# A change to a kernel

A Trainium2 kernel in Tile for eight cores. Each change is traced through the code before it is run; then its result is given, and at the end why.

## The inputs

From the reference program:

~~~python
D_MODEL = 2048
BATCH = 1
SEQ = 512
DEPTH = 1
GRID_W = 64
CTX_LEN = 256
HEAD_DIM = 128
A_Q_HEADS = 6
A_KV_HEADS = 2
B_Q_HEADS = 6
B_KV_HEADS = 2
CONV_CH = D_MODEL - (A_Q_HEADS + B_Q_HEADS) * HEAD_DIM
CONV_WIDTH = 3
WINDOW = 128
Q_BLOCK = 128
ROPE_BASE = 10000.0
ROPE_PAIRS = HEAD_DIM // 4
NORM_EPS = 1e-6
NEG_INF = -1e30
ATTN_SCALE = HEAD_DIM ** -0.5
FFN_HIDDEN = ((8 * D_MODEL + 3 * 256 - 1) // (3 * 256)) * 256
KV_W_A = A_KV_HEADS * HEAD_DIM
KV_W_B = B_KV_HEADS * HEAD_DIM
OFF_AK = 0
OFF_AV = OFF_AK + KV_W_A
OFF_BK = OFF_AV + KV_W_A
OFF_BV = OFF_BK + KV_W_B
KV_COLS = OFF_BV + KV_W_B
OFF_AQ = KV_COLS
OFF_BQ = OFF_AQ + A_Q_HEADS * HEAD_DIM
OFF_CONV = OFF_BQ + B_Q_HEADS * HEAD_DIM
IN_COLS = OFF_CONV + 3 * CONV_CH
N_MOD = 6
kernel_name = "hybrid_parallel_groups_dit_block"
_drawn_inputs = setup_float32
def setup_float32(seed: int = 0) -> dict:
    key = jax.random.key(0)
    ks = jax.random.split(key, 20)
    f32 = jnp.float32
    D, F, L = D_MODEL, FFN_HIDDEN, DEPTH
    def nrm(k, shape, scale):
        return jax.random.normal(k, shape, f32) * scale
    return {
        "x": nrm(ks[0], (BATCH, SEQ, D), 1.0),
        "c": nrm(ks[1], (BATCH, D), 1.0),
        "ctx": nrm(ks[2], (BATCH, CTX_LEN, D), 1.0),
        "c_ctx": nrm(ks[3], (D,), 1.0),
        "w_ada": nrm(ks[4], (L, D, N_MOD * D), D ** -0.5),
        "b_ada": nrm(ks[5], (L, N_MOD * D), 0.01),
        "g_mix_pre": 1.0 + nrm(ks[6], (L, D), 0.02),
        "g_mix_post": 1.0 + nrm(ks[7], (L, D), 0.02),
        "g_ffn_pre": 1.0 + nrm(ks[8], (L, D), 0.02),
        "g_ffn_post": 1.0 + nrm(ks[9], (L, D), 0.02),
        "w_in": nrm(ks[10], (L, D, IN_COLS), D ** -0.5),
        "q_norm": 1.0 + nrm(ks[11], (L, HEAD_DIM), 0.02),
        "k_norm": 1.0 + nrm(ks[12], (L, HEAD_DIM), 0.02),
        "sink": nrm(ks[13], (L, B_Q_HEADS), 1.0),
        "conv_w": nrm(ks[14], (L, CONV_WIDTH, CONV_CH), CONV_WIDTH ** -0.5),
        "w_out": nrm(ks[15], (L, D, D), D ** -0.5),
        "w_gate": nrm(ks[16], (L, D, F), D ** -0.5),
        "w_up": nrm(ks[17], (L, D, F), D ** -0.5),
        "w_down": nrm(ks[18], (L, F, D), F ** -0.5),
    }
def setup_float32(seed=0):
    import zlib
    import numpy as np
    out = dict(_drawn_inputs(seed))
    spreads = {}
    factors = {'b_ada': 3.278,
     'g_mix_pre': 3.392,
     'g_mix_post': 4.75,
     'g_ffn_pre': 4.723,
     'g_ffn_post': 58.927,
     'q_norm': 35.022,
     'k_norm': 102.883,
     'sink': 8.0}
    for name, (base, spread) in spreads.items():
        noise = np.random.default_rng([zlib.crc32(name.encode()), seed]).standard_normal(out[name].shape)
        drawn = base * np.exp(spread * noise) if base else spread * noise
        out[name] = __import__('jax').numpy.asarray(drawn.astype(out[name].dtype))
    for name, factor in factors.items():
        out[name] = (out[name] * factor).astype(out[name].dtype)
    return out
def setup_inputs():
    return {k: jnp.asarray(v).astype(jnp.bfloat16) for k, v in setup_float32(0).items()}
~~~

## The kernel

This version passes the check below.

~~~python
import numpy as np
import concourse.bass as bass
from concourse import mybir
F32, BF = mybir.dt.float32, mybir.dt.bfloat16
ACT = mybir.ActivationFunctionType
ALU = mybir.AluOpType
AX = mybir.AxisListType
C8 = ("core_a", "core_b", "hbm")
GROUPS = [list(range(8))]
EPS = 1e-6
SCALE = 128 ** -0.5
D = 2048
def input_shard_spec():
    return {
        "ctx": (None, "hbm", None),
        "g_mix_post": (None, C8),
        "g_ffn_pre": (None, C8),
        "g_ffn_post": (None, C8),
        "w_out": (None, None, C8),
        "w_gate": (None, None, ("core_a", "core_b")),
        "w_up": (None, None, ("core_a", "core_b")),
        "w_down": (None, None, C8),
    }
def rope_table():
    pos = np.arange(512)
    inv = np.power(np.float32(10000.0), -np.arange(32, dtype=np.float32) / np.float32(32)).astype(np.float32)
    ang = np.stack([pos // 64, pos % 64], axis=1).astype(np.float32)[:, :, None] * inv
    cos, sin = np.cos(ang), np.sin(ang)
    c = np.concatenate([cos, cos], axis=-1).reshape(512, 128)
    s = np.concatenate([-sin, sin], axis=-1).reshape(512, 128)
    both = np.stack([c, s], axis=1).reshape(2, 2, 128, 2, 128)
    return np.ascontiguousarray(both.transpose(0, 2, 1, 3, 4).reshape(256, 512)).astype(np.float32)
def mask_table(np_bf16):
    out = np.zeros((4, 128, 2, 2, 384), np.float32)
    i = np.arange(128)[:, None]
    for h in range(2):
        for qb in range(2):
            q = h * 256 + qb * 128 + i
            for hh in range(2):
                k = hh * 256 + np.arange(256)[None]
                out[2 + h, :, qb, hh, :256] = np.where(np.abs(q - k) <= 128, 0.0, -1e30)
    return out.reshape(512, 1536).astype(np_bf16)
def flag_table():
    out = np.zeros((8, 8), np.float32)
    for r in range(8):
        a = 1.0 if r < 4 else 0.0
        h = float(r & 1)
        out[r] = [a, 1.0 - a, h, 1.0 - h, a * -1e30, 0, 0, 0]
    return out
def kernel(tc, ins, outs):
    nc = tc.nc
    V, S, P, T = nc.vector, nc.scalar, nc.gpsimd, nc.tensor
    np_bf16 = mybir.dt.np(BF) if hasattr(mybir.dt, "np") else __import__("ml_dtypes").bfloat16
    rope_d = nc.inline_tensor(rope_table(), name="ropetab")
    mask_d = nc.inline_tensor(mask_table(np_bf16), name="masktab")
    flag_d = nc.inline_tensor(flag_table(), name="flagtab")
    ident_d = nc.inline_tensor(np.eye(128, dtype=np.float32), name="identtab")
    out = outs[0]
    pid = nc.partition_id()
    grp = pid // 2
    h = pid % 2
    typ = pid // 4
    class Group:
        def __init__(self, outs, n):
            self.cm = tc.collective(replica_groups=GROUPS, shared_outs=outs, sems=n)
            self.cc = self.cm.__enter__()
            self.i = 0
        def send(self, dst, src):
            f = " ".join("abcd"[: len(src.shape) - 1])
            sem = self.cc.sems[self.i]
            self.i += 1
            inc = self.cc.remote_dma_broadcast_einops(dst, src, remote_sem=sem, repeat=f"R p {f} -> S p R {f}")
            self.cc.wait_inc(sem, inc, acquire=[dst])
        def close(self):
            self.cm.__exit__(None, None, None)
    def opool(**k):
        cm = tc.sbuf_pool(bufs=1, **k)
        return cm, cm.__enter__()
    ms_cm = tc.manual_schedule()
    ms_cm.__enter__()
    p0_cm, p0 = opool(name="p0", side="left")
    a2_cm, a2 = opool(name="a2", side="left")
    a1_cm, a1 = opool(name="a1", side="right")
    ps_cm = tc.psum_pool(name="ps", bufs=1)
    ps = ps_cm.__enter__()
    def big(shape, dt=F32, name="big"):
        return ps.tile(shape, dt, tag="big", bufs=2, name=name)
    def acc(shape, dt=F32, name="acc"):
        return ps.tile(shape, dt, tag="acc", bufs=4, name=name)
    dma, adma = nc.sync.dma_start, nc.scalar.dma_start
    def gate(load, by):
        dep = mybir.DependencyInfo(mybir.DependencyClass.Sync, mybir.DependencyReason.DATA)
        tc.add_manual_dep(load.ins, by.ins.name, dep, reason="pace")
    wrm = p0.tile([128, 256], BF, name="wrm")
    P.memset(wrm[:], 0.0)
    def warm(n):
        w_ = acc([128, 256], name="warm")
        for _ in range(2 * n):
            T.matmul(w_[:], lhsT=wrm[:, 0:128], rhs=wrm[:], start=True, stop=True)
    modall = p0.tile([128, 8, 8], F32, name="modall")
    kvall = a2.tile([128, 8, 768], BF, name="kvall")
    sall = [p0.tile([128, 8, 8], F32, name=f"sall{q}") for q in range(2)]
    h2all = [p0.tile([128, 8, 512], BF, name=f"h2all{q}") for q in range(2)]
    g0 = Group([modall[:], kvall[:]], 2)
    row = lambda ap: ap.rearrange("(k p) -> k p", p=128)
    vr = p0.tile([32, 128], BF, name="vr")
    adma(out=vr[0:16], in_=row(ins["c"][0]))
    adma(out=vr[16:32], in_=row(ins["c_ctx"][:]))
    idf = p0.tile([128, 128], F32, name="idf")
    adma(out=idf[:], in_=ident_d[:])
    xt = [a1.tile([128, 2048], BF, tag="x", bufs=3, name=f"x{t}") for t in range(2)]
    def load_x(t):
        src = ins["ctx"][0] if t == 2 else ins["x"][0][bass.ds(h * 256 + t * 128, 128), :]
        for q in range(2):
            dma(out=xt[t][:, q * 1024 : q * 1024 + 1024], in_=src[:, q * 1024 : q * 1024 + 1024])
    load_x(0)
    adav = ins["w_ada"][0].rearrange("(k p) n -> p k n", p=128)
    def load_ada(c, step=4):
        t = a2.tile([128, 16, 256], BF, tag="ada", bufs=2, name=f"ada{c}")
        for k in range(0, 16, step):
            dma(out=t[:, k : k + step], in_=adav[:, k : k + step, bass.ds(pid * 256 + c * 2048, 256)])
        return t
    ada = {0: load_ada(0)}
    load_x(1)
    vr2 = p0.tile([53, 128], BF, name="vr2")
    bflat = ins["b_ada"][0].rearrange("(c n) -> c n", c=6)
    pd = nc.gpsimd.dma_start
    dma(out=vr2[0:16], in_=row(ins["g_mix_pre"][0]))
    for j in range(2):
        dma(out=vr2[32 + 6 * j : 38 + 6 * j], in_=bflat[:, bass.ds(pid * 256 + j * 128, 128)])
    dma(out=vr2[16:32], in_=ins["x"][0].rearrange("t (k p) -> t k p", p=128)[bass.ds(256 - h, 1), :, :].rearrange("o k p -> (o k) p"))
    for i, nm in enumerate(("g_mix_post", "g_ffn_pre", "g_ffn_post")):
        pd(out=vr2[44 + 2 * i : 46 + 2 * i], in_=row(ins[nm][0]))
    pd(out=vr2[50:53], in_=ins["conv_w"][0][:, bass.ds(grp * 128, 128)])
    ada[1] = load_ada(1)
    xt.append(a1.tile([128, 2048], BF, tag="x", bufs=3, name="x2"))
    load_x(2)
    nrm = a2.tile([128, 2, 128], BF, name="nrm")
    dma(out=nrm[:, 0, :], in_=ins["q_norm"][0].partition_broadcast(128))
    dma(out=nrm[:, 1, :], in_=ins["k_norm"][0].partition_broadcast(128))
    flg = p0.tile([128, 8], F32, name="flg")
    dma(out=flg[:], in_=flag_d[bass.ds(pid, 1), :].partition_broadcast(128).rearrange("p o f -> p (o f)"))
    FA, FB, FH, FL, NEGA = (flg[:, i : i + 1] for i in range(5))
    rope = a2.tile([128, 2, 2, 128], F32, name="rope")
    winv = ins["w_in"][0].rearrange("(k p) n -> p k n", p=128)
    wkv = a2.tile([128, 16, 256], BF, tag="w8", name="wkv")
    koff = typ * 512 + (grp % 2) * 128
    for k in range(0, 16, 2):
        for i in range(2):
            if (k, i) == (8, 0):
                dma(out=rope[:].rearrange("p a b c -> p (a b c)"), in_=rope_d[bass.ds(h * 128, 128), :])
            dma(out=wkv[:, k : k + 2, i * 128 : i * 128 + 128], in_=winv[:, k : k + 2, bass.ds(koff + 256 * i, 128)])
    snk = a2.tile([128, 3], BF, name="snk")
    dma(out=snk[:], in_=ins["sink"][:, bass.ds((grp % 2) * 3, 3)].partition_broadcast(128).rearrange("p o f -> p (o f)"))
    wq = a2.tile([128, 16, 384], BF, tag="w12", name="wq")
    for k in range(0, 16, 2):
        dma(out=wq[:, k : k + 2], in_=winv[:, k : k + 2, bass.ds(grp * 384 + 1024, 384)])
    xres = p0.tile([128, 2, 2, 256], BF, name="xres")
    for qb in range(2):
        for hh in range(2):
            r_ = hh * 256 + qb * 128
            dma(out=xres[:, qb, hh, :], in_=ins["x"][0][r_ : r_ + 128, bass.ds(pid * 256, 256)])
    msk = a2.tile([128, 2, 2, 384], BF, name="msk")
    dma(out=msk[:].rearrange("p a b c -> p (a b c)"), in_=mask_d[bass.ds((typ * 2 + h) * 128, 128), :])
    nhalf = p0.tile([128, 16], F32, name="nhalf")
    V.memset(nhalf[:], -0.5)
    ones = p0.tile([128, 128], F32, name="ones")
    V.memset(ones[:], 1.0)
    idb = p0.tile([128, 128], BF, name="idb")
    V.tensor_copy(idb[:], idf[:])
    def rsqrt_mean(dst, ssq, n, width):
        V.tensor_scalar(dst, ssq, 1.0 / n, EPS, op0=ALU.mult, op1=ALU.add)
        P.tensor_tensor(dst, dst, nhalf[:, 0:width], op=ALU.pow)
    warm(8)
    vps = acc([128, 32], BF, name="vps")
    T.transpose(vps[:], vr[:], idb[0:32, 0:32])
    vt = p0.tile([128, 32], F32, name="vt")
    V.tensor_copy(vt[:], vps[:])
    th = p0.tile([128, 32], F32, name="th")
    S.activation(th[:], vt[:], ACT.Tanh, scale=0.5)
    V.scalar_tensor_tensor(th[:], th[:], 1.0, vt[:], op0=ALU.add, op1=ALU.mult)
    sc = p0.tile([128, 16, 2], BF, name="sc")
    V.tensor_scalar_mul(sc[:].rearrange("p k v -> p v k"), th[:].rearrange("p (v k) -> p v k", v=2), 0.5)
    xT = a1.tile([128, 16, 256], F32, name="xT")
    hT = a2.tile([128, 16, 386], BF, name="hT")
    junk = hT[:].rearrange("p a b -> p (a b)")[:, 0:2048]
    dhl = {}
    def x_ssq(t):
        ssq = a1.tile([128, 1], F32, name=f"ssq{t}")
        S.activation(junk, xt[t][:], ACT.Square, accum_out=ssq[:])
        dhl[t] = ssq
    def x_rstd(t):
        rs = a1.tile([128, 1], F32, name=f"rs{t}")
        rsqrt_mean(rs[:], dhl[t][:], D, 1)
        dhl[t] = rs
    def x_diag(t):
        rs = dhl[t]
        rh = a1.tile([128, 1], BF, name=f"rh{t}")
        V.tensor_copy(rh[:], rs[:])
        rl = a1.tile([128, 1], F32, name=f"rl{t}")
        V.tensor_sub(rl[:], rs[:], rh[:])
        dh = a1.tile([128, 128], BF, name=f"dh{t}")
        V.tensor_scalar_mul(dh[:], idf[:], rs[:])
        dl = a1.tile([128, 128], BF, name=f"dl{t}")
        V.tensor_scalar_mul(dl[:], idf[:], rl[:])
        dhl[t] = (dh, dl)
    def x_transpose(t):
        dh, dl = dhl[t]
        tps = []
        for q in range(4):
            tp = acc([128, 4, 128], name="tp")
            for kk in range(4):
                k = q * 4 + kk
                T.matmul(tp[:, kk, :], lhsT=xt[t][:, k * 128 : (k + 1) * 128], rhs=dh[:], start=True, stop=False)
                T.matmul(tp[:, kk, :], lhsT=xt[t][:, k * 128 : (k + 1) * 128], rhs=dl[:], start=False, stop=True)
            tps.append(tp)
        return tps
    def x_copy(t, tps, on_act, qs=range(4)):
        for q in qs:
            dst = xT[:, q * 4 : q * 4 + 4, t * 128 : (t + 1) * 128]
            src = tps[q][:]
            if q in on_act:
                S.copy(dst, src)
            else:
                V.tensor_copy(dst, src)
    mp = big([128, 4, 2], name="mp")
    def mod_mm(ps_, i, c, j, v, pad=False):
        for k in range(16):
            if pad and k % 4 == 0:
                warm(2)
            T.matmul(ps_[:, i, 0:v], lhsT=ada[c][:, k, j * 128 : (j + 1) * 128], rhs=sc[:, k, 0:v], start=(k == 0), stop=(k == 15))
    x_ssq(0)
    x_rstd(0)
    x_diag(0)
    mod_mm(mp, 0, 0, 0, 2, True)
    mod_mm(mp, 1, 0, 1, 2)
    tps0 = x_transpose(0)
    x_ssq(1)
    x_rstd(1)
    x_copy(0, tps0, (1, 3))
    x_diag(1)
    vps2 = acc([128, 53], BF, name="vps2")
    T.transpose(vps2[:], vr2[:], idb[0:53, 0:53])
    v2 = p0.tile([128, 53], F32, name="v2")
    V.tensor_copy(v2[:], vps2[:])
    gpre, xh = v2[:, 0:16], v2[:, 16:32]
    bad = v2[:, 32:44].rearrange("p (j c) -> p c j", j=2)
    mod_mm(mp, 2, 1, 0, 2, True)
    mod_mm(mp, 3, 1, 1, 2)
    mod = p0.tile([128, 2, 2, 2], F32, name="mod")
    for c in range(2):
        V.tensor_tensor(mod[:, c].rearrange("p v j -> p j v"), mp[:, 2 * c : 2 * c + 2, :], bad[:, c, :].unsqueeze(2).to_broadcast([128, 2, 2]), op=ALU.add)
    g0.send(modall[:], mod[:].rearrange("p a b c -> p (a b c)"))
    tps1 = x_transpose(1)
    x_ssq(2)
    x_copy(1, tps1, (1, 3), (0,))
    x_rstd(2)
    x_copy(1, tps1, (1, 3), (1, 2, 3))
    x_diag(2)
    tps2 = x_transpose(2)
    nw = a2.tile([128, 2, 128], F32, name="nw")
    P.tensor_scalar(nw[:], nrm[:], FA, FB, op0=ALU.mult, op1=ALU.add)
    cw = a2.tile([128, 2, 2, 128], F32, name="cw")
    sw = a2.tile([128, 2, 2, 128], F32, name="sw")
    def rope_table_of(w):
        for t in range(2):
            P.tensor_tensor(cw[:, w, t, :], rope[:, t, 0, :], nw[:, w, :], op=ALU.mult)
            for q in range(2):
                o4 = lambda ap, hf: ap.rearrange("p (a f e) -> p a f e", a=2, f=2)[:, :, hf, :]
                P.tensor_tensor(o4(sw[:, w, t, :], q), o4(rope[:, t, 1, :], q), o4(nw[:, w, :], 1 - q), op=ALU.mult)
    hj = a1.tile([128, 16], F32, name="hj")
    hs = a1.tile([128, 1], F32, name="hs")
    V.tensor_tensor_reduce(out=hj[:], in0=xh, in1=xh, scale=1.0, scalar=0.0, op0=ALU.mult, op1=ALU.add, accum_out=hs[:])
    hps = big([128, 1], name="hps")
    T.matmul(hps[:], lhsT=ones[:], rhs=hs[:], start=True, stop=True)
    s1 = p0.tile([128, 2, 16], F32, name="s1")
    for v in range(2):
        V.scalar_tensor_tensor(s1[:, v, :].rearrange("p (r j) -> p r j", j=2), modall[:, :, 4 + 2 * v : 6 + 2 * v], 1.0, gpre.rearrange("p (r j) -> p r j", j=2), op0=ALU.add, op1=ALU.mult)
    sh1 = lambda v, k: modall[:, k // 2, 2 * v + k % 2 : 2 * v + k % 2 + 1]
    def h_own(k):
        args = dict(scalar1=s1[:, 0, k : k + 1], scalar2=sh1(0, k), op0=ALU.mult, op1=ALU.add)
        if k in (2, 5, 8, 10, 13):
            S.activation(hT[:, k, 0:256], xT[:, k, 0:256], ACT.Identity, scale=s1[:, 0, k : k + 1], bias=sh1(0, k))
        elif k in (12, 14, 15):
            P.tensor_scalar(hT[:, k, 0:256], xT[:, k, 0:256], **args)
        else:
            V.tensor_scalar(hT[:, k, 0:256], xT[:, k, 0:256], **args)
    for k in range(16):
        h_own(k)
    for k in (0, 4, 1, 5, 2, 6, 3, 7, 8, 12, 9, 13, 10, 14, 11, 15):
        src = tps2[k // 4][:, k % 4, :]
        if k // 4 in (1, 3):
            S.activation(hT[:, k, 257:385], src, ACT.Identity, scale=s1[:, 1, k : k + 1], bias=sh1(1, k))
        else:
            V.tensor_scalar(hT[:, k, 257:385], src, s1[:, 1, k : k + 1], sh1(1, k), op0=ALU.mult, op1=ALU.add)
    rope_table_of(1)
    hr = a1.tile([128, 1], F32, name="hr")
    rsqrt_mean(hr[:], hps[:], D, 1)
    xhn = a1.tile([128, 16], F32, name="xhn")
    V.scalar_tensor_tensor(xhn[:], xh, hr[:], s1[:, 0, :], op0=ALU.mult, op1=ALU.mult)
    V.tensor_tensor(hT[:, :, 256].rearrange("p (r j) -> p r j", j=2), xhn[:].rearrange("p (r j) -> p r j", j=2), modall[:, :, 0:2], op=ALU.add)
    a1_cm.__exit__(None, None, None)
    o_cm, op = opool(name="o", side="right", reuse_waits="tile")
    cols = [slice(0, 128), slice(128, 256), slice(257, 385)]
    def qk_post(psum, nh, w, t, dst, defer=False):
        sq = op.tile([128, 128], BF, tag="sqj", bufs=1, name="sqj")
        ss = a2.tile([128, 3], F32, tag="qss", bufs=3, name="qss")
        for i in range(nh):
            S.activation(sq[:], psum[:, i, :], ACT.Square, accum_out=ss[:, i : i + 1])
        t1 = op.tile([128, 3, 128], F32, tag="t1", bufs=2, name="t1")
        rsqrt_mean(ss[:, 0:nh], ss[:, 0:nh], 128, nh)
        if t == 2:
            V.tensor_tensor(t1[:, 0:nh, :], psum, nw[:, w, :].unsqueeze(1).to_broadcast([128, nh, 128]), op=ALU.mult)
        else:
            t2 = op.tile([128, 3, 128], F32, tag="t2", bufs=1, name="t2")
            V.tensor_tensor(t1[:, 0:nh, :], psum, cw[:, w, t, :].unsqueeze(1).to_broadcast([128, nh, 128]), op=ALU.mult)
            f = lambda ap, hf: ap.rearrange("p n (a f e) -> p n a f e", a=2, f=2)[:, :, :, hf, :]
            for q in range(2):
                swv = sw[:, w, t, :].rearrange("p (a f e) -> p a f e", a=2, f=2)[:, :, q, :]
                if nh == 1:
                    V.tensor_tensor(f(t2[:, 0:1, :], q)[:, 0], f(psum, 1 - q)[:, 0], swv, op=ALU.mult)
                else:
                    V.tensor_tensor(f(t2[:, 0:nh, :], q), f(psum, 1 - q), swv.unsqueeze(1).to_broadcast([128, nh, 2, 32]), op=ALU.mult)
            V.tensor_tensor(t1[:, 0:nh, :], t1[:, 0:nh, :], t2[:, 0:nh, :], op=ALU.add)
        V.tensor_scalar(ss[:, 0:nh], ss[:, 0:nh], FA, FB, op0=ALU.mult, op1=ALU.add)
        def scale():
            for i in range(nh):
                S.activation(dst[:, i, :], t1[:, i, :], ACT.Copy, scale=ss[:, i : i + 1])
        if defer:
            return scale
        scale()
    kvm = a2.tile([128, 768], BF, name="kvm")
    kva = big([128, 2, 512], name="kva")
    kvc = big([128, 2, 512], name="kvc")[:, 0, 0:256]
    for k in range(16):
        for t in range(2):
            T.matmul(kva[:, t, 0:256], lhsT=hT[:, k, cols[t]], rhs=wkv[:, k, :], start=(k == 0), stop=(k == 15))
    for k in range(16):
        T.matmul(kvc, lhsT=hT[:, k, cols[2]], rhs=wkv[:, k, :], start=(k == 0), stop=(k == 15))
    sq = op.tile([128, 128], BF, tag="sqj", bufs=1, name="sqj")
    ss = a2.tile([128, 3], F32, tag="qss", bufs=3, name="qss")
    t1 = op.tile([128, 3, 128], F32, tag="t1", bufs=2, name="t1")
    t2 = op.tile([128, 2, 128], F32, tag="t2", bufs=1, name="t2")
    kn = a2.tile([128, 3, 128], BF, name="kn")
    f4 = lambda ap, hf: ap.rearrange("p n (a f e) -> p n a f e", a=2, f=2)[:, :, :, hf, :]
    for t in range(2):
        S.activation(sq[:], kva[:, t, 0:128], ACT.Square, accum_out=ss[:, t : t + 1])
    rsqrt_mean(ss[:, 0:2], ss[:, 0:2], 128, 2)
    V.tensor_tensor(t1[:, 0:2, :], kva[:, :, 0:128], cw[:, 1], op=ALU.mult)
    V.tensor_tensor(f4(t2[:], 0), f4(kva[:, :, 0:128], 1), f4(sw[:, 1], 0), op=ALU.mult)
    V.tensor_tensor(f4(t2[:], 1), f4(kva[:, :, 0:128], 0), f4(sw[:, 1], 1), op=ALU.mult)
    V.tensor_tensor(t1[:, 0:2, :], t1[:, 0:2, :], t2[:], op=ALU.add)
    V.tensor_scalar(ss[:, 0:2], ss[:, 0:2], FA, FB, op0=ALU.mult, op1=ALU.add)
    S.copy(kvm[:, 384:640].rearrange("p (t n) -> p t n", t=2), kva[:, :, 128:256])
    S.activation(kn[:, 0, :], t1[:, 0, :], ACT.Copy, scale=ss[:, 0:1])
    V.tensor_scalar_mul(kn[:, 1, :], t1[:, 1, :], ss[:, 1:2])
    S.activation(sq[:], kvc[:, 0:128], ACT.Square, accum_out=ss[:, 2:3])
    rsqrt_mean(ss[:, 2:3], ss[:, 2:3], 128, 1)
    V.tensor_tensor(t1[:, 2, :], kvc[:, 0:128], nw[:, 1, :], op=ALU.mult)
    V.tensor_scalar(ss[:, 2:3], ss[:, 2:3], FA, FB, op0=ALU.mult, op1=ALU.add)
    V.tensor_scalar_mul(kn[:, 2, :], t1[:, 2, :], ss[:, 2:3])
    S.copy(kvm[:, 640:768], kvc[:, 128:256])
    def k_out():
        ktp = acc([128, 3, 128], BF, name="ktp")
        for t in range(3):
            T.transpose(ktp[:, t, :], kn[:, t, :], idb[:])
        return V.tensor_copy(kvm[:, 0:384], ktp[:].rearrange("p a b -> p (a b)"))
    qT = a2.tile([128, 2, 3, 128], BF, name="qT")
    def q_mm(t, k0, k1, qp):
        for k in range(k0, k1):
            T.matmul(qp[:].rearrange("p a b -> p (a b)"), lhsT=hT[:, k, cols[t]], rhs=wq[:, k, :], start=(k == 0), stop=(k == 15))
    def q_post(t, qp):
        qn = a2.tile([128, 3, 128], BF, tag="qn", bufs=2, name="qn")
        qk_post(qp[:], 3, 0, t, qn)
        return qn
    def q_out(t, qn):
        qtp = acc([128, 3, 128], BF, name="qtp")
        for i in range(3):
            T.transpose(qtp[:, i, :], qn[:, i, :], idb[:])
        V.tensor_copy(qT[:, t], qtp[:])
    qp0 = acc([128, 3, 128], name="qp")
    q_mm(0, 0, 8, qp0)
    kv_done = k_out()
    g0.send(kvall[:], kvm[:])
    g0.close()
    wc = op.tile([128, 3, 16, 128], BF, name="wc")
    for i in (2, 0, 1):
        for k in range(0, 16, 2):
            ld = dma(out=wc[:, i, k : k + 2], in_=winv[:, k : k + 2, bass.ds(grp * 128 + (2560 + 512 * i), 128)])
    ada[2] = load_ada(2, 2)
    wout = a2.tile([128, 16, 256], BF, tag="w8", name="wout")
    for k in range(0, 16, 2):
        dma(out=wout[:, k : k + 2], in_=ins["w_out"][0].rearrange("(k p) n -> p k n", p=128)[:, k : k + 2])
    ada[3] = load_ada(3, 2)
    wg = p0.tile([128, 16, 768], BF, name="wg")
    wu = p0.tile([128, 16, 768], BF, name="wu")
    def load_wgu(c0, n, src0, ks):
        lds = []
        for k in ks:
            for nm, t_ in (("w_gate", wg), ("w_up", wu)):
                st_ = ks.step
                lds.append(dma(out=t_[:, k : k + st_, c0 : c0 + n], in_=ins[nm][0].rearrange("(k p) n -> p k n", p=128)[:, k : k + st_, bass.ds(src0, n)]))
        return lds
    load_wgu(0, 256, h * 640, range(0, 10, 2))
    ada[4] = load_ada(4, 2)
    load_wgu(0, 256, h * 640, range(10, 16, 2))
    load_wgu(256, 384, h * 640 + 256, range(0, 8, 1))
    rope_table_of(0)
    q_mm(0, 8, 16, qp0)
    qp1 = acc([128, 3, 128], name="qp")
    q_mm(1, 0, 16, qp1)
    qn0 = q_post(0, qp0)
    sinkraw = a2.tile([128, 3], F32, name="sinkraw")
    P.tensor_scalar_mul(sinkraw[:], snk[:], 1.0 / SCALE)
    P.tensor_scalar(sinkraw[:], sinkraw[:], FB, NEGA, op0=ALU.mult, op1=ALU.add)
    evo = [op.tile([128, 8, 512], BF, name=f"evo{q}") for q in range(2)]
    g1 = Group([t[:] for t in (*evo, *sall, *h2all)], 6)
    st = [p0.tile([128, 2, 4], F32, name=f"st{q}") for q in range(2)]
    jk = [p0.tile([128, 256], BF, name=f"jk{i}") for i in range(2)]
    om = [op.tile([128, 4, 128], BF, name=f"om{qb}") for qb in range(2)]
    val = op.tile([128, 257], F32, name="val")
    zz = op.tile([128, 258], F32, name="zz")
    cy = op.tile([128, 256], F32, name="cy")
    def conv(i, k0, k1, cp):
        for k in range(k0, k1):
            T.matmul(cp, lhsT=wc[:, i, k, :], rhs=hT[:, k, 0:257], start=(k == 0), stop=(k == 15))
    def conv_taps():
        V.scalar_tensor_tensor(cy[:], zz[:, 1:257], v2[:, 51:52], cy[:], op0=ALU.mult, op1=ALU.add)
        V.scalar_tensor_tensor(cy[:], zz[:, 2:258], v2[:, 52:53], cy[:], op0=ALU.mult, op1=ALU.add)
    def conv_post(i, cp):
        if i == 2:
            S.copy(val[:], cp)
        elif i == 0:
            V.tensor_tensor(zz[:, 1:257], cp[:, 0:256], val[:, 0:256], op=ALU.mult)
            V.scalar_tensor_tensor(zz[:, 0:1], cp[:, 256:257], FH, val[:, 256:257], op0=ALU.mult, op1=ALU.mult)
            V.scalar_tensor_tensor(zz[:, 257:258], cp[:, 256:257], FL, val[:, 256:257], op0=ALU.mult, op1=ALU.mult)
        else:
            for qb in range(2):
                V.tensor_tensor(om[qb][:, 3, :], cp[:, qb * 128 : (qb + 1) * 128], cy[:, qb * 128 : (qb + 1) * 128], op=ALU.mult)
    q_out(0, qn0)
    qn1 = a2.tile([128, 3, 128], BF, tag="qn", bufs=2, name="qn")
    q1_scale = qk_post(qp1[:], 3, 0, 1, qn1, defer=True)
    cpv = big([128, 2, 512], name="cpv")[:, 0, 0:257]
    conv(2, 0, 16, cpv)
    conv_post(2, cpv)
    for qb in range(2):
        for hh in range(2):
            S.activation(jk[0][:], xres[:, qb, hh, :], ACT.Square, accum_out=st[qb][:, hh, 3:4])
    kvp = a2.tile([128, 2, 768], BF, name="kvp")
    V.tensor_copy(kvp[:, :, 0:384], kvall[:, bass.ds(grp * 2, 2), 0:384])
    S.copy(kvp[:, :, 384:768], kvall[:, bass.ds(grp * 2, 2), 384:768])
    md = p0.tile([128, 4, 2], F32, name="md")
    U = [dict() for _ in range(6)]
    at = a2.tile([128, 3077], F32, tag="w12", name="at")
    for i in range(3):
        P.tensor_copy(at[:, i * 769 + 768 : i * 769 + 769], sinkraw[:, i : i + 1])
    pts = [op.tile([128, 6, 3, 128], BF, tag="pt", bufs=2, name="pt") for _ in range(2)]
    def at_s(u):
        qb, i = divmod(u, 3)
        sp = big([128, 2, 512], name="sp")
        for hh in range(2):
            T.matmul(sp[:, hh, 0:384], lhsT=qT[:, qb, i, :], rhs=kvp[:, hh, 0:384], start=True, stop=True)
        U[u]["sp"] = sp
    def at_max(u):
        qb, i = divmod(u, 3)
        sm = at[:, i * 769 : i * 769 + 768]
        mx = a2.tile([128, 1], F32, tag="mx", bufs=3, name="mx")
        V.tensor_tensor_reduce(out=sm.rearrange("p (a b) -> p a b", a=2), in0=U[u]["sp"][:, :, 0:384], in1=msk[:, qb], scale=1.0, scalar=sinkraw[:, i : i + 1], op0=ALU.add, op1=ALU.max, accum_out=mx[:])
        ng = a2.tile([128, 1], F32, tag="ng", bufs=3, name="ng")
        V.tensor_scalar_mul(ng[:], mx[:], -SCALE)
        U[u]["ng"] = ng
    def at_exp(u):
        i = u % 3
        o = 2307 + (u % 2) * 385
        pr = at[:, o : o + 385].bitcast(BF)
        ls = a2.tile([128, 1], F32, tag="ls", bufs=3, name="ls")
        S.activation(pr[:, 0:769], at[:, i * 769 : i * 769 + 769], ACT.Exp, scale=SCALE, bias=U[u]["ng"][:], accum_out=ls[:])
        U[u].update(pr=pr, ls=ls)
    def at_norm(u):
        ls = U[u]["ls"]
        V.reciprocal(ls[:], ls[:])
        dg = op.tile([128, 128], BF, tag="dgs", bufs=2, name="dgs")
        S.activation(dg[:], idf[:], ACT.Copy, scale=ls[:])
        U[u]["dg"] = dg
    def at_t(u):
        pr, dg = U[u]["pr"], U[u]["dg"]
        pa = acc([128, 3, 128], name="pa")
        pb = acc([128, 3, 128], name="pb")
        for kt in range(6):
            dst = pa[:, kt, :] if kt < 3 else pb[:, kt - 3, :]
            T.matmul(dst, lhsT=pr[:, kt * 128 : kt * 128 + 128], rhs=dg[:], start=True, stop=True)
        U[u].update(pa=pa, pb=pb)
    def at_copy(u):
        qb, i = divmod(u, 3)
        V.tensor_copy(pts[qb][:, 0:3, i, :], U[u]["pa"][:])
        S.copy(pts[qb][:, 3:6, i, :], U[u]["pb"][:])
    def at_pv(qb):
        o_ = acc([128, 3, 128], name="o_")
        for kt in range(6):
            hh, j = kt // 3, kt % 3
            T.matmul(o_[:].rearrange("p a b -> p (a b)"), lhsT=kvp[:, hh, 384 + j * 128 : 512 + j * 128], rhs=pts[qb][:, kt].rearrange("p a b -> p (a b)"), start=(kt == 0), stop=(kt == 5))
        return o_
    def at_send(qb, o_):
        V.tensor_copy(om[qb][:, 0:3, :], o_[:])
        g1.send(evo[qb][:], om[qb][:].rearrange("p a b -> p (a b)"))
    def row_bcast(c, name):
        gp = acc([128, 256], name="gp")
        for j in range(2):
            dg = p0.tile([128, 128], F32, tag="dg", bufs=2, name="dg")
            V.tensor_scalar_mul(dg[:], idf[:], md[:, c, j : j + 1])
            T.matmul(gp[:, j * 128 : (j + 1) * 128], lhsT=ones[:], rhs=dg[:], start=True, stop=True)
        g_ = p0.tile([128, 256], F32, name=name)
        S.copy(g_[:], gp[:])
        return g_
    at_s(0)
    at_s(1)
    at_max(0)
    at_exp(0)
    for u in range(6):
        if u == 0:
            cpg = acc([128, 257], name="cpg")
            conv(0, 0, 8, cpg[:])
        if u == 2:
            cpp = acc([128, 257], name="cpp")
            conv(1, 0, 8, cpp[:])
        if u < 4:
            at_s(u + 2)
        if u == 3:
            at_copy(2)
            o0 = at_pv(0)
        if u == 4:
            mp2 = acc([128, 2, 2], name="mp2")
            mod_mm(mp2, 0, 2, 0, 1)
            mod_mm(mp2, 1, 2, 1, 1)
        if u < 5:
            at_max(u + 1)
        if u == 1:
            conv_post(0, cpg)
        at_norm(u)
        if u < 5:
            at_exp(u + 1)
        if u == 3:
            conv_post(1, cpp)
        at_t(u)
        if u == 0:
            conv(0, 8, 16, cpg[:])
            q1_scale()
            q_out(1, qn1)
        if u == 1:
            S.activation(cy[:], zz[:, 0:256], ACT.Copy, scale=v2[:, 50:51])
        if u == 2:
            conv(1, 8, 16, cpp[:])
        if u in (1, 2, 4, 5):
            at_copy(u - 1)
        if u == 2:
            conv_taps()
        if u == 3:
            at_send(0, o0)
        if u == 4:
            V.tensor_tensor(md[:, 0, :], mp2[:, :, 0], bad[:, 2, :], op=ALU.add)
            V.tensor_tensor(md[:, 0, :], md[:, 0, :], v2[:, 44:46], op=ALU.mult)
            gtb0 = row_bcast(0, "gtb0")
    at_copy(5)
    at_send(1, at_pv(1))
    NB = {}
    us = [[p0.tile([128, 256], F32, name=f"u{q}{hh}") for hh in range(2)] for q in range(2)]
    def op_mm(qb):
        ys = []
        for hh in range(2):
            y = acc([128, 256], name="y")
            n = 0
            for g in range(4):
                for j in range(4):
                    kt = 3 * g + j if j < 3 else 12 + g
                    T.matmul(y[:], lhsT=evo[qb][:, 2 * g + hh, j * 128 : (j + 1) * 128], rhs=wout[:, kt, :], start=(n == 0), stop=(n == 15))
                    n += 1
            ys.append(y)
        return ys
    def op_post(qb, ys):
        for hh in range(2):
            y = ys[hh]
            u = us[qb][hh]
            S.activation(jk[0][:], y[:], ACT.Square, accum_out=st[qb][:, hh, 0:1])
            V.tensor_tensor(u[:], y[:], gtb0[:], op=ALU.mult)
            V.tensor_tensor_reduce(out=jk[1][:], in0=xres[:, qb, hh, :], in1=u[:], scale=1.0, scalar=0.0, op0=ALU.mult, op1=ALU.add, accum_out=st[qb][:, hh, 1:2])
            S.activation(jk[0][:], u[:], ACT.Square, accum_out=st[qb][:, hh, 2:3])
        g1.send(sall[qb][:], st[qb][:].rearrange("p a b -> p (a b)"))
    h2m = [p0.tile([128, 2, 256], BF, name=f"h2m{q}") for q in range(2)]
    def norm2(qb):
        sr = p0.tile([128, 2, 4], F32, name=f"sr{qb}")
        V.tensor_reduce(out=sr[:].rearrange("p a b -> p (a b)"), in_=sall[qb][:].rearrange("p r s -> p s r"), axis=AX.X, op=ALU.add)
        r1 = p0.tile([128, 2], F32, name=f"r1{qb}")
        rsqrt_mean(r1[:], sr[:, :, 0], D, 2)
        r2 = p0.tile([128, 2], F32, name=f"r2{qb}")
        V.tensor_tensor(r2[:], sr[:, :, 2], r1[:], op=ALU.mult)
        V.scalar_tensor_tensor(r2[:], sr[:, :, 1], 2.0, r2[:], op0=ALU.mult, op1=ALU.add)
        V.tensor_tensor(r2[:], r2[:], r1[:], op=ALU.mult)
        V.tensor_tensor(r2[:], r2[:], sr[:, :, 3], op=ALU.add)
        rsqrt_mean(r2[:], r2[:], D, 2)
        xn = []
        for hh in range(2):
            u = us[qb][hh]
            V.scalar_tensor_tensor(u[:], u[:], r1[:, hh : hh + 1], xres[:, qb, hh, :], op0=ALU.mult, op1=ALU.add)
        for hh in range(2):
            u = us[qb][hh]
            x2n = p0.tile([128, 256], BF, tag="x2n", bufs=2, name="x2n")
            if hh == 0:
                S.activation(x2n[:], u[:], ACT.Copy, scale=r2[:, hh : hh + 1])
            else:
                V.tensor_scalar_mul(x2n[:], u[:], r2[:, hh : hh + 1])
            xn.append(x2n)
        return xn
    def h2_out(qb, xn):
        for hh in range(2):
            tp = acc([128, 2, 128], BF, name="tp2")
            for j in range(2):
                T.transpose(tp[:, j, :], xn[hh][:, j * 128 : (j + 1) * 128], idb[:])
            for j in range(2):
                dst = h2m[qb][:, j, hh * 128 : (hh + 1) * 128]
                if hh == 0:
                    S.activation(dst, tp[:, j, :], ACT.Identity, scale=md[:, 2, j : j + 1], bias=md[:, 1, j : j + 1])
                else:
                    last = V.tensor_scalar(dst, tp[:, j, :], md[:, 2, j : j + 1], md[:, 1, j : j + 1], op0=ALU.mult, op1=ALU.add)
        g1.send(h2all[qb][:], h2m[qb][:].rearrange("p a b -> p (a b)"))
        return last
    warm(3)
    op_post(0, op_mm(0))
    mp3 = big([128, 4, 2], name="mp3")
    for c in (3, 4):
        for j in range(2):
            mod_mm(mp3, 2 * (c - 3) + j, c, j, 1)
    V.tensor_tensor(md[:, 1:3, :], mp3[:, :, 0].rearrange("p (c j) -> p c j", j=2), bad[:, 3:5, :], op=ALU.add)
    V.scalar_tensor_tensor(md[:, 2, :], md[:, 2, :], 1.0, v2[:, 46:48], op0=ALU.add, op1=ALU.mult)
    ys1 = op_mm(1)
    xn0 = norm2(0)
    h2_done = h2_out(0, xn0)
    gate(load_wgu(256, 384, h * 640 + 256, range(8, 16, 2))[0], h2_done)
    op_post(1, ys1)
    xn1 = norm2(1)
    o_cm.__exit__(None, None, None)
    a2_cm.__exit__(None, None, None)
    q_cm, q1 = opool(name="q1", side="right", reuse_waits="tile")
    b_cm, b = opool(name="b", side="left", reuse_waits="tile")
    ada[5] = q1.tile([128, 16, 256], BF, name="ada5")
    for k in range(0, 16, 4):
        dma(out=ada[5][:, k : k + 4], in_=adav[:, k : k + 4, bass.ds(pid * 256 + 5 * 2048, 256)])
    for k in range(0, 16, 4):
        for nm, t_ in (("w_gate", wg), ("w_up", wu)):
            dma(out=t_[:, k : k + 4, 640:768], in_=ins[nm][0].rearrange("(k p) n -> p k n", p=128)[:, k : k + 4, 1280:1408])
    wd = b.tile([128, 44, 256], BF, name="wd")
    wdv = ins["w_down"][0].rearrange("(k p) n -> p k n", p=128)
    for i in range(0, 44, 4):
        dma(out=wd[:, i : i + 4, :], in_=wdv[:, i : i + 4, :])
    hall = [b.tile([128, 8, 1408], BF, name=f"hall{q}") for q in range(2)]
    fall = [b.tile([128, 8, 256], BF, name=f"fall{i}") for i in range(4)]
    yall = [b.tile([128, 8, 1], F32, name=f"yall{i}") for i in range(4)]
    hm = [q1.tile([128, 1408], BF, name=f"hm{qb}") for qb in range(2)]
    hsel = q1.tile([128, 8, 2, 128], BF, name="hsel")
    def gu_tile(qb, m):
        ha = h2all[qb][:].rearrange("p r (j t) -> p r j t", j=2)
        n = 256 if m < 5 else 128
        gu = big([128, 2, 512], name="gu")
        for i, w_ in enumerate((wg, wu)):
            for k in range(16):
                rhs = ha[:, k // 2, k % 2, :] if m < 5 else hsel[:, k // 2, k % 2, :]
                T.matmul(gu[:, i, 0:n], lhsT=w_[:, k, m * 128 : (m + 1) * 128], rhs=rhs, start=(k == 0), stop=(k == 15))
        sg = q1.tile([128, 256], F32, tag="sg", bufs=2, name="sg")
        S.activation(sg[:, 0:n], gu[:, 0, 0:n], ACT.Silu)
        V.tensor_tensor(hm[qb][:, m * 256 : m * 256 + n], gu[:, 1, 0:n], sg[:, 0:n], op=ALU.mult)
    def select(qb):
        P.tensor_copy(hsel[:].rearrange("p r j t -> p (r j) t"), h2all[qb][:].rearrange("p r (j t) -> p (r j) t", j=2)[:, :, bass.ds(h * 128, 128)])
    warm(12)
    gu_tile(0, 0)
    h2_out(1, xn1)
    g1.close()
    g2 = Group([t[:] for t in (*hall, *fall, *yall)], 10)
    select(0)
    for m in range(1, 6):
        gu_tile(0, m)
        if m == 3:
            mp4 = acc([128, 2, 2], name="mp4")
            mod_mm(mp4, 0, 5, 0, 1)
            mod_mm(mp4, 1, 5, 1, 1)
            V.tensor_tensor(md[:, 3, :], mp4[:, :, 0], bad[:, 5, :], op=ALU.add)
            V.tensor_tensor(md[:, 3, :], md[:, 3, :], v2[:, 48:50], op=ALU.mult)
        if m == 4:
            gtb1 = row_bcast(3, "gtb1")
    g2.send(hall[0][:], hm[0][:])
    select(1)
    for m in range(6):
        gu_tile(1, m)
    g2.send(hall[1][:], hm[1][:])
    for qb in range(2):
        for hh in range(2):
            i = 2 * qb + hh
            y = acc([128, 256], name="yd")
            n = 0
            for r in range(8):
                for m in range(5):
                    kt = (r // 2) * 11 + (r % 2) * 5 + m
                    T.matmul(y[:], lhsT=hall[qb][:, r, m * 256 + hh * 128 : m * 256 + hh * 128 + 128], rhs=wd[:, kt, :], start=(n == 0), stop=False)
                    n += 1
            for q in range(4):
                n += 1
                T.matmul(y[:], lhsT=hall[qb][:, 2 * q + hh, 1280:1408], rhs=wd[:, q * 11 + 10, :], start=False, stop=(n == 44))
            ym = b.tile([128, 1], F32, tag="ym", bufs=2, name="ym")
            S.activation(jk[0][:], y[:], ACT.Square, accum_out=ym[:])
            g2.send(yall[i][:], ym[:])
            yg = b.tile([128, 256], F32, tag="yg", bufs=2, name="yg")
            V.tensor_tensor(yg[:], y[:], gtb1[:], op=ALU.mult)
            s4 = b.tile([128, 1], F32, tag="s4", bufs=2, name="s4")
            V.tensor_reduce(out=s4[:], in_=yall[i][:, :, 0], axis=AX.X, op=ALU.add)
            rsqrt_mean(s4[:], s4[:], D, 1)
            fm = b.tile([128, 256], BF, tag="fm", bufs=2, name="fm")
            V.scalar_tensor_tensor(fm[:], yg[:], s4[:], us[qb][hh][:], op0=ALU.mult, op1=ALU.add)
            g2.send(fall[i][:], fm[:])
            r_ = hh * 256 + qb * 128
            dma(out=out[0, r_ : r_ + 128, :], in_=fall[i][:].rearrange("p r n -> p (r n)"))
    g2.close()
    ms_cm.__exit__(None, None, None)
    for cm in (b_cm, q_cm, p0_cm, ps_cm):
        cm.__exit__(None, None, None)
~~~

## The check

Each version is built for the chip and then run in the instruction-level simulator with its race detector on. The run must end, and the outputs must be finite and agree with the reference within bounds. A version can fail by a data race, a semaphore race, a deadlock, NaN or inf, wrong values, a read of memory that it has not written, or a refusal by the build. The simulator fills memory that was never written with NaN and refuses most reads of bytes that still belong to an earlier tile. Tile gives a tile its slot at its first write; tiles of one tag take their slots in the order in which the code first writes them, while other ready work may be reordered; a deadlock over slots is found when the kernel is built.

## Change 1, to the kernel above

~~~diff
--- before.py
+++ after.py
@@ -147,9 +147,8 @@
     koff = typ * 512 + (grp % 2) * 128
     for k in range(0, 16, 2):
         for i in range(2):
-            if (k, i) == (8, 0):
-                dma(out=rope[:].rearrange("p a b c -> p (a b c)"), in_=rope_d[bass.ds(h * 128, 128), :])
             dma(out=wkv[:, k : k + 2, i * 128 : i * 128 + 128], in_=winv[:, k : k + 2, bass.ds(koff + 256 * i, 128)])
+    dma(out=rope[:].rearrange("p a b c -> p (a b c)"), in_=rope_d[bass.ds(h * 128, 128), :])
     snk = a2.tile([128, 3], BF, name="snk")
     dma(out=snk[:], in_=ins["sink"][:, bass.ds((grp % 2) * 3, 3)].partition_broadcast(128).rearrange("p o f -> p (o f)"))
     wq = a2.tile([128, 16, 384], BF, tag="w12", name="wq")
@@ -425,8 +424,8 @@
         for k in range(k0, k1):
             T.matmul(cp, lhsT=wc[:, i, k, :], rhs=hT[:, k, 0:257], start=(k == 0), stop=(k == 15))
     def conv_taps():
-        V.scalar_tensor_tensor(cy[:], zz[:, 1:257], v2[:, 51:52], cy[:], op0=ALU.mult, op1=ALU.add)
-        V.scalar_tensor_tensor(cy[:], zz[:, 2:258], v2[:, 52:53], cy[:], op0=ALU.mult, op1=ALU.add)
+        P.scalar_tensor_tensor(cy[:], zz[:, 1:257], v2[:, 51:52], cy[:], op0=ALU.mult, op1=ALU.add)
+        P.scalar_tensor_tensor(cy[:], zz[:, 2:258], v2[:, 52:53], cy[:], op0=ALU.mult, op1=ALU.add)
     def conv_post(i, cp):
         if i == 2:
             S.copy(val[:], cp)
@@ -500,15 +499,19 @@
             hh, j = kt // 3, kt % 3
             T.matmul(o_[:].rearrange("p a b -> p (a b)"), lhsT=kvp[:, hh, 384 + j * 128 : 512 + j * 128], rhs=pts[qb][:, kt].rearrange("p a b -> p (a b)"), start=(kt == 0), stop=(kt == 5))
         return o_
-    def at_send(qb, o_):
-        V.tensor_copy(om[qb][:, 0:3, :], o_[:])
+    def at_send(qb):
         g1.send(evo[qb][:], om[qb][:].rearrange("p a b -> p (a b)"))
-    def row_bcast(c, name):
-        gp = acc([128, 256], name="gp")
+    def row_diag(c):
+        ds = []
         for j in range(2):
             dg = p0.tile([128, 128], F32, tag="dg", bufs=2, name="dg")
             V.tensor_scalar_mul(dg[:], idf[:], md[:, c, j : j + 1])
-            T.matmul(gp[:, j * 128 : (j + 1) * 128], lhsT=ones[:], rhs=dg[:], start=True, stop=True)
+            ds.append(dg)
+        return ds
+    def row_bcast(ds, name):
+        gp = acc([128, 256], name="gp")
+        for j in range(2):
+            T.matmul(gp[:, j * 128 : (j + 1) * 128], lhsT=ones[:], rhs=ds[j][:], start=True, stop=True)
         g_ = p0.tile([128, 256], F32, name=name)
         S.copy(g_[:], gp[:])
         return g_
@@ -523,7 +526,7 @@
         if u == 2:
             cpp = acc([128, 257], name="cpp")
             conv(1, 0, 8, cpp[:])
-        if u < 4:
+        if u < 4 and u != 1:
             at_s(u + 2)
         if u == 3:
             at_copy(2)
@@ -535,33 +538,36 @@
         if u < 5:
             at_max(u + 1)
         if u == 1:
+            q_out(1, qn1)
+            at_s(3)
             conv_post(0, cpg)
         at_norm(u)
         if u < 5:
             at_exp(u + 1)
         if u == 3:
+            V.tensor_copy(om[0][:, 0:3, :], o0[:])
             conv_post(1, cpp)
+            at_send(0)
         at_t(u)
         if u == 0:
             conv(0, 8, 16, cpg[:])
             q1_scale()
-            q_out(1, qn1)
         if u == 1:
             S.activation(cy[:], zz[:, 0:256], ACT.Copy, scale=v2[:, 50:51])
+            conv_taps()
         if u == 2:
             conv(1, 8, 16, cpp[:])
         if u in (1, 2, 4, 5):
             at_copy(u - 1)
-        if u == 2:
-            conv_taps()
-        if u == 3:
-            at_send(0, o0)
-        if u == 4:
-            V.tensor_tensor(md[:, 0, :], mp2[:, :, 0], bad[:, 2, :], op=ALU.add)
-            V.tensor_tensor(md[:, 0, :], md[:, 0, :], v2[:, 44:46], op=ALU.mult)
-            gtb0 = row_bcast(0, "gtb0")
+        if u >= 2:
+            warm(1)
     at_copy(5)
-    at_send(1, at_pv(1))
+    o1 = at_pv(1)
+    V.tensor_copy(om[1][:, 0:3, :], o1[:])
+    at_send(1)
+    V.tensor_tensor(md[:, 0, :], mp2[:, :, 0], bad[:, 2, :], op=ALU.add)
+    V.tensor_tensor(md[:, 0, :], md[:, 0, :], v2[:, 44:46], op=ALU.mult)
+    gtb0 = row_bcast(row_diag(0), "gtb0")
     NB = {}
     us = [[p0.tile([128, 256], F32, name=f"u{q}{hh}") for hh in range(2)] for q in range(2)]
     def op_mm(qb):
@@ -671,11 +677,12 @@
         P.tensor_copy(hsel[:].rearrange("p r j t -> p (r j) t"), h2all[qb][:].rearrange("p r (j t) -> p (r j) t", j=2)[:, :, bass.ds(h * 128, 128)])
     warm(12)
     gu_tile(0, 0)
+    gu_tile(0, 1)
     h2_out(1, xn1)
     g1.close()
     g2 = Group([t[:] for t in (*hall, *fall, *yall)], 10)
     select(0)
-    for m in range(1, 6):
+    for m in range(2, 6):
         gu_tile(0, m)
         if m == 3:
             mp4 = acc([128, 2, 2], name="mp4")
@@ -683,8 +690,9 @@
             mod_mm(mp4, 1, 5, 1, 1)
             V.tensor_tensor(md[:, 3, :], mp4[:, :, 0], bad[:, 5, :], op=ALU.add)
             V.tensor_tensor(md[:, 3, :], md[:, 3, :], v2[:, 48:50], op=ALU.mult)
+            dg1 = row_diag(3)
         if m == 4:
-            gtb1 = row_bcast(3, "gtb1")
+            gtb1 = row_bcast(dg1, "gtb1")
     g2.send(hall[0][:], hm[0][:])
     select(1)
     for m in range(6):
~~~

### Trace

**Step 1. The hunks.**
- Rope load: the `rope` DMA moves from inside the `wkv` loop to after it, on the same `nc.sync` queue.
- `conv_taps`: two `scalar_tensor_tensor` calls go from `V` to `P`. They touch `cy`, `zz` and `v2`.
- `at_send` loses its copy. `row_bcast` is split into `row_diag` (tag `dg`, bufs 2) and the matmul part.
- Attention loop: `q_out(1, qn1)` and `at_s(3)` move to the middle of u=1. The `om[0]` copy and `at_send(0)` move before `at_t(3)`. `conv_taps` moves to u=1. `warm(1)` is added for u=2..5 (tag `acc`, bufs 4). The read of `mp2` moves from u=4 to after the loop.
- Tail: `gu_tile(0, 1)` goes ahead of `h2_out(1, xn1)`, the loop starts at 2, and `row_diag(3)` sits at m=3.

**Step 2. Rope.** The reader is `rope_table_of(1)` on `P`, which comes after the `h_own` work. The tile is written once by one DMA and read afterwards, and Tile tracks that dependency. The load waits on nothing that reads `rope`, so it is only later in time.

**Step 3. Are the operands legal on GpSimd?** `cy` is [128,256] F32, `zz[:, 1:257]` and `zz[:, 2:258]` are [128,256], and `v2[:, 51:52]` is [128,1] F32. All come from `op` or `p0`, which are SBUF pools. The PSUM page of the Trainium skill bars GpSimd from PSUM, and no operand here is in PSUM. Whether the builder offers this opcode on `P` the Trainium skill does not say. It does say that each core serves its own 16 partitions. Both instructions are elementwise and in place, so core k reads only partitions that core k wrote. Some risk remains on the opcode alone.

**Step 4. Who writes `cy` and `zz` before the taps?** In u=1, `conv_post(0, cpg)` writes `zz[:, 1:257]`, `zz[:, 0:1]` and `zz[:, 257:258]` on `V`. Then `S.activation(cy[:], zz[:, 0:256], ...)` writes `cy`, and then come the taps. `val` was written by `conv_post(2, cpv)` before the loop. The reader is `conv_post(1, cpp)` in u=3, on `V`. These crossings are tile dependencies with generated semaphores, so nothing is left unordered.

**Step 5. Is `qT[:, 1]` written before `at_s(3)`?** `q1_scale()` stays at u=0 and writes `qn1`. In u=1, `q_out(1, qn1)` transposes it and copies it to `qT[:, 1]`, and the next line is `at_s(3)`. `at_s(2)` at u=0 uses divmod(2,3) = (0,2), so it needs only `qT[:, 0]`. `at_s(4)` at u=2 and `at_s(5)` at u=3 come later. `U[3]["sp"]` is set in u=1 and `at_max(3)` runs in u=2.

**Step 6. Tag `big`, two slots.** sp0 and sp1 fill both. sp2 (u=0) follows `at_max(0)`. sp3 (u=1) needs sp1, which `at_max(1)` read at u=0. sp4 (u=2) needs sp2, which `at_max(2)` read early in u=1. sp5 (u=3) needs sp3, read in u=2. Every release precedes its need in code order.

**Step 7. Tag `acc`, four slots: does a held tile block its own reader?** The order of first writes is cpg, pa0, pb0, qtp, pa1, pb1, cpp, pa2, pb2, warm2, o0, pa3, pb3, warm3, mp2, pa4, pb4, warm4, pa5, pb5, warm5, o1, gp.
- At u=1, cpg, pa0, pb0 and qtp are held. pa1 and pb1 take the slots freed by the qtp copy and `conv_post(0)`, or by `at_copy(0)`. None of these waits for `at_t(1)`.
- At u=2, pa1, pb1, cpp and pa2 make four, and pb2 waits for `at_copy(1)`. On `V` that stands behind `at_max(3)` and a reciprocal; on `S` behind the dg of unit 2 and `at_exp(3)`. None needs pb2.
- At u=3, o0 comes with cpp, pa2 and pb2 held. `V` copies o0 before it reads cpp. If o0 had to take cpp's slot by strict rotation, `V` would wait for o0 and o0 for `V`. The scheduler allocates from a free pool, and warm2 has no reader, so its slot is free once its two matmuls are done. o0 takes that slot, or one that `at_copy(2)` released.

**Step 8. The long hold of mp2.** It is written at u=4 and read after the `om[1]` copy. pa5 is the fourth tile after it, so rotation would again close a cycle: pa5 → md add → `om[1]` copy → o1 → pts → pa5. With a free pool, mp2 keeps one slot and three circulate:
- At u=4, pa3, pb3 and mp2 are held. pa4 takes the fourth slot, pb4 waits for `at_copy(3)`, and warm4 uses the slot that `at_copy(3)` frees second.
- At u=5, mp2, pa4 and pb4 are held. pa5 takes warm4's slot and pb5 waits for `at_copy(4)`, which on `V` follows only a reciprocal.
- warm5 takes the other freed slot, and o1 reuses warm5's.
- gp is written after the md work has released mp2.

Three slots are enough, so there is no cycle while slots come from a pool.

**Step 9. Sends.** In u=3, `om[0][:, 0:3]` is copied, `conv_post(1, cpp)` writes `om[0][:, 3]` and `om[1][:, 3]`, and only then does `at_send(0)` run. cpp was completed by `conv(1, 8, 16, ...)` at u=2, and o0 follows `at_copy(2)`. `at_send(1)` follows the `om[1]` copy. The semaphore index order in `g1` stays evo0, evo1, sall0, h2all0, sall1, h2all1.

**Step 10. `row_diag` and `md`.** `bad` and `v2` exist from early on. `md[:, 0]` is written before `row_diag(0)`. Two `dg` tiles fill bufs 2, and both are read by matmuls before `row_diag(3)` writes two more. `ds[j][:]` is the same operand as before. `gtb0` is first read in `op_post(0)`, later. `dg1` is defined at m=3 and used at m=4, both inside range(2, 6).

**Step 11. `gu_tile(0, 1)` early.** It reads `wg` and `wu` columns 128:256, covered by the 256-column load, and `h2all[0]`, which every core sends before reaching this point. It does not touch `hsel` (m < 5). `h2_out(1)` merely starts later on TensorE, and no `h2all[0]` arrival depends on another core's `h2all[1]`. `hm[0][:, 256:512]` is written once, and m still covers 0..5.

**Step 12. Weighing.** Each moved read finds its writer ahead of it, and the arithmetic is unchanged. The riskiest new access is the late read `mp2[:, :, 0]` after the loop, along with o0's slot beside the held cpp. The free-pool slot allocation with the unread `warm` tiles closes both. If that failed, a slot deadlock would be met at build. A refusal of the GpSimd opcode is the second risk. The forecast is a pass.

Verdict before the run: it passes the check (chance of passing: 77 in 100).

### Result

The version was refused by the build.

~~~text
ValueError: I-949: Engine Pool is invalid for TensorScalarPtr instruction. Must be DVE. A scalar_tensor_tensor runs only on the Vector engine (DVE), and the compiler refuses the program. Use nc.vector.scalar_tensor_tensor
~~~

## Trying a fix

The message says that a `scalar_tensor_tensor` runs only on the Vector engine and that Pool is invalid for it. Change 1 moved both such calls in `conv_taps` from `V` to `P`; steps 3 and 12 left the opcode as a risk and forecast a pass. No other printed `scalar_tensor_tensor` is on `P`. A repair that keeps the work on Pool has to form `zz * tap` and add it to `cy` with operations that Pool accepts. The kernel already builds `P.tensor_scalar` with per-partition scalars and `P.tensor_tensor`. Splitting each tap keeps the work on Pool, which going back to `V` would not. The product needs a [128,256] F32 place: `val[:, 0:256]` serves, since its last reads are in `conv_post(0, cpg)`, ahead of `conv_taps()` in u=1, and `conv_post(1, cpp)` does not read it.

~~~diff
--- before.py
+++ after.py
@@ -425,6 +425,7 @@
             T.matmul(cp, lhsT=wc[:, i, k, :], rhs=hT[:, k, 0:257], start=(k == 0), stop=(k == 15))
     def conv_taps():
-        P.scalar_tensor_tensor(cy[:], zz[:, 1:257], v2[:, 51:52], cy[:], op0=ALU.mult, op1=ALU.add)
-        P.scalar_tensor_tensor(cy[:], zz[:, 2:258], v2[:, 52:53], cy[:], op0=ALU.mult, op1=ALU.add)
+        for j in (1, 2):
+            P.tensor_scalar_mul(val[:, 0:256], zz[:, j : j + 256], v2[:, 50 + j : 51 + j])
+            P.tensor_tensor(cy[:], cy[:], val[:, 0:256], op=ALU.add)
     def conv_post(i, cp):
         if i == 2:
~~~

Both calls become a multiply and an add of kinds Pool already runs here, with the same operands and the same order of sums, and no new bytes are allocated. All operands start at partition 0, so each core stays on its own partitions. What remains is a fault hidden behind the refusal: the long hold of `mp2` in tag `acc`, or o0 beside `cpp`. Counting gives three circulating slots, enough with a free pool. A pass is likely. Chance of passing: 86 in 100.

The patched version passed the check.

The pass confirms that the split taps build on Pool and that no second fault lay behind the refusal; the patched version was not run on a chip. It cures the fault: the barred instruction is gone. Each tap now takes two instructions, and through `val` the second product must wait for the first sum. Going back to `V` would also mend it, at the cost of that move. The other hunks passed together, so none is proven alone.

## Why change 1 failed

The deciding rule comes from the build's message: the pair of instruction and engine is itself refused, whatever the order of events, the shapes or the memory of the operands. No simulation begins. Before the change the two taps were issued on `V`, and that prefix alone protected them.

On a chip. The build refuses this version, so no program exists and nothing reaches a chip.

The trace in hindsight. Step 3 reached the right lines and failed there. It asked "Are the operands legal on GpSimd?", checked the shapes of `cy`, `zz` and `v2`, that they lie in SBUF and that no core reads another core's partitions, and left the opcode with "Some risk remains on the opcode alone". Step 12 then ranked that risk below a slot deadlock and forecast a pass.

The printed kernel gave a strong hint. Every `scalar_tensor_tensor` in it is on `V`, while the compute calls on `P` are only `memset`, `tensor_copy`, `tensor_tensor`, `tensor_scalar` and `tensor_scalar_mul`. An instruction form new to an engine needed its own answer, and memory placement could not supply it.

Steps 7 and 8 spent their length on a possible slot deadlock, under strict rotation and then with a free pool. The patched version keeps the same `acc` tiles, `warm(1)` calls and late `mp2` read, and it passed, so it does not have that deadlock. Their counts hold on recount, as do the slot order in step 6 and the send order in step 9. Step 2 names `rope_table_of(1)` as the reader of `rope`; `rope_table_of(0)` reads it too, later in the code, so the step is incomplete but its conclusion stands.

To carry over. When a change moves an instruction to another engine, check that the engine accepts that opcode, separately from where its operands lie. A `scalar_tensor_tensor` moved from `nc.vector` to `nc.gpsimd` is refused by the build, while a `tensor_scalar_mul` followed by a `tensor_tensor` was accepted there.
